# A change to a kernel

A Trainium2 kernel in Tile. Each change is traced through the code before it is run; then its result is given, and at the end why.

## The inputs

From the reference program:

~~~python
D_MODEL = 1024
BATCH = 1
SEQ = 512
DEPTH = 1
DEC_BATCH = 8
DEC_SEQ = 8
PAST_LEN = 1024
PAGE_SIZE = 128
ATTN_GROUPS = ((128, 1), (512, 4), (2048, 16))
N_GROUPS = 3
HEADS_PER_GROUP = 4
ATTN_HEAD_DIM = 128
N_ATTN_HEADS = N_GROUPS * HEADS_PER_GROUP
ATTN_QKV_W = N_ATTN_HEADS * ATTN_HEAD_DIM
ATTN_OUT_W = HEADS_PER_GROUP * ATTN_HEAD_DIM
BAND_BLOCK = 128
HG_EXPAND = 128
HG_HEADS = D_MODEL // HG_EXPAND
HG_DK = HG_EXPAND
HG_DV = D_MODEL // HG_HEADS
HG_W = HG_HEADS * HG_DK
HG_CHUNK = 64
D_FF = 4 * D_MODEL
SPLITS = [ATTN_QKV_W, 2 * ATTN_QKV_W, 3 * ATTN_QKV_W,
          3 * ATTN_QKV_W + HG_W, 3 * ATTN_QKV_W + 2 * HG_W, 3 * ATTN_QKV_W + 3 * HG_W,
          3 * ATTN_QKV_W + 4 * HG_W, 3 * ATTN_QKV_W + 4 * HG_W + D_MODEL]
N_IN = 3 * ATTN_QKV_W + 4 * HG_W + 2 * D_MODEL
DN_ALPHA = (2 * DEPTH) ** 0.25
DN_BETA = (8 * DEPTH) ** -0.25
LN_EPS = 1e-5
RMS_EPS = 1e-6
kernel_name = "hybrid_dilated_attn_hgrn2_decoder_step"
F32 = jnp.float32
~~~

The reference program's inputs, by name, type and shape:

~~~text
x_prompt: float32 [1, 512, 1024]
x_sample: float32 [8, 8, 1024]
c_prompt: float32 [1, 1024]
c_sample: float32 [8, 1024]
cache_kv_w128: float32 [1, 8, 128, 2, 4, 128]
cache_kv_w512: float32 [1, 8, 512, 2, 4, 128]
cache_kv_w2048: float32 [1, 8, 1024, 2, 4, 128]
state_hgrn: float32 [1, 8, 8, 128, 128]
w_ada: float32 [1, 1024, 6144]
b_ada: float32 [1, 6144]
w_in: float32 [1, 1024, 10752]
lb_param: float32 [2, 1024]
hg_norm_w: float32 [1, 128]
w_branch_a: float32 [1, 512, 1024]
w_branch_b: float32 [1, 1024, 1024]
w_out: float32 [1, 1024, 1024]
ln1_g: float32 [1, 1024]
ln1_b: float32 [1, 1024]
w_up: float32 [1, 1024, 4096]
b_up: float32 [1, 4096]
w_down: float32 [1, 4096, 1024]
b_down: float32 [1, 1024]
ln2_g: float32 [1, 1024]
ln2_b: float32 [1, 1024]
~~~

## The kernel

This version passes the check below. Parts that the changes do not touch are left out, as marked.

~~~python
import math
from collections import deque
from contextlib import ExitStack
import numpy as np
import concourse.bass as bass
import concourse.tile as tile
from concourse import mybir
from concourse._compat import with_exitstack
F32 = mybir.dt.float32
F32R = mybir.dt.float32r
U8 = mybir.dt.uint8
AF = mybir.ActivationFunctionType
OP = mybir.AluOpType
AX = mybir.AxisListType
D = 1024
KT = D // 128
NP = 512
NB = 8
NTK = 8
NS = NB * NTK
NT = NP + NS
HF = NT // 2
NH = 4
DIL = (1, 4, 16)
CACHE = (128, 512, 1024)
NEG = -1.0e30
ALPHA = 2.0 ** 0.25
LN_EPS = 1e-5
RMS_EPS = 1e-6
QSCALE = 128.0 ** -0.5
SLOPES = (2.0 ** (-8.0 * np.arange(1, 13, dtype=np.float32) / 12)).astype(np.float32).reshape(3, 4)
C_ID, C_M0, C_M1, C_M2, C_SBC, C_SBN, C_BM, C_END = 0, 128, 384, 512, 640, 1024, 1384, 1392
LEVELS = (0, 1, 2, 4, 8, 16, 32, 64)
ROWS = {"b_ada": 0, "b_up": 48, "ln1_g": 80, "ln1_b": 88, "b_down": 96, "lb_param": 104, "hg_norm_w": 120}
def shape_constants():
# ... lines 36 to 43 left out
    for g in range(3):
        for p in range(128):
# ... lines 46 to 61 left out
            for t2 in range(NTK):
                d = t - t2
                if d >= 0 and d % DIL[g] == 0:
                    row[56 + t2] = -sl * np.float32(d)
            c[p, C_SBN + g * 120:C_SBN + (g + 1) * 120] = row
    for p in range(NS):
        c[p, C_BM + p // NTK] = 1.0
    m = np.zeros((128, 8, 128), np.float32)
    for n, h in enumerate(LEVELS):
        if h == 0:
            m[:, n] = i == j
# ... lines 73 to 75 left out
class Side:
    def __init__(self, lanes):
        self.lanes = {n: deque() for n in lanes}
        self.ready = {n: 0.0 for n in lanes}
        self.turn = deque(lanes)
        self.now = 0.0
        self.credit = 0.0
    def add(self, lane, gen):
        self.lanes[lane].append(gen)
    def busy(self, lanes=None):
        return any(self.lanes[n] for n in (lanes or self.lanes))
    def run(self, n):
        try:
            c, d = next(self.lanes[n][0])
        except StopIteration:
            self.lanes[n].popleft()
            return
        self.now += c
        self.credit -= c
        self.ready[n] = self.now + d
    def pump(self, main, rho):
        self.now += main
        self.credit = min(self.credit + main * rho, 2500.0)
        for _ in range(len(self.turn)):
            n = self.turn[0]
            self.turn.rotate(-1)
            if self.credit > 0 and self.lanes[n] and self.ready[n] <= self.now:
                self.run(n)
    def drain(self, lanes=None, until=None):
        names = [n for n in self.turn if lanes is None or n in lanes]
        while any(self.lanes[n] for n in names) and not (until and until()):
            n = min((n for n in names if self.lanes[n]), key=lambda n: self.ready[n])
            self.now = max(self.now, self.ready[n])
            self.run(n)
@with_exitstack
def decoder_step(ctx, tc, I, O):
    nc = tc.nc
    consts = ctx.enter_context(tc.tile_pool(name="consts", bufs=1))
    pages = ctx.enter_context(tc.tile_pool(name="pages", bufs=76))
    small = ctx.enter_context(tc.tile_pool(name="small", bufs=2))
    dram = ctx.enter_context(tc.tile_pool(name="dram", bufs=1, space=bass.MemoryType.DRAM))
    psum = ctx.enter_context(tc.tile_pool(name="psum", bufs=2, space=bass.MemoryType.PSUM))
    ctx.enter_context(tc.manual_schedule())
    V, A, G, PE, SP = nc.vector, nc.scalar, nc.gpsimd, nc.tensor, nc.sync
    side = Side(("p", "s0", "s1", "r"))
    def page(shape, name, dtype=F32):
        return pages.tile(shape, dtype, name=name, tag="page")
    def bank(shape, tag, bufs=2):
        return psum.tile(shape, F32, name=tag, tag=tag, bufs=bufs)
    def tiny(shape, name, bufs=2):
        return small.tile(shape, F32, name=name, tag=name, bufs=bufs)
    V_ADA, V_BUP, V_L1G, V_L1B, V_BD, V_HN = (ROWS[n] for n in ("b_ada", "b_up", "ln1_g", "ln1_b", "b_down", "hg_norm_w"))
    ctile = consts.tile([72, 128], F32, name="ctile")
    SP.dma_start(ctile, I["c_rows"])
    cst = consts.tile([128, C_END], F32, name="cst")
    SP.dma_start(cst, I["cst"])
    ident = cst[:, C_ID:C_ID + 128]
    vecs = consts.tile([128, 128], F32, name="vecs")
    SP.dma_start(vecs, I["rows"])
    xtm = []
    for b in range(5):
        rows = 128 if b < 4 else NS
        ps_ = []
        for e in range(2):
            t = page([128, 512], "xtm")
            src = I["x_prompt"][0, b * 128:(b + 1) * 128] if b < 4 else I["x_sample"].rearrange("b t d -> (b t) d")
            SP.dma_start(t[:rows], src[:, e * 512:(e + 1) * 512])
            ps_.append(t)
        xtm.append(ps_)
    lm = consts.tile([128, 8, 128], U8, name="lm")
    ones_s = consts.tile([128, 32], F32, name="ones_s")
    G.memset(ones_s, 1.0 / D)
    comb = consts.tile([128, 128], F32, name="comb")
    G.memset(comb, 1.0 / 32)
    epsl = consts.tile([128, 1], F32, name="epsl")
    G.memset(epsl, LN_EPS)
    epsr = consts.tile([128, 1], F32, name="epsr")
    G.memset(epsr, RMS_EPS)
    units = []
    def unit(src, row0, nk, col0, W, blocks):
        units.append(dict(src=src, row0=row0, nk=nk, col0=col0, W=W, blocks=blocks, pages=None))
    load_q = deque()
    live_pages = [0]
    NW = [32]
    def load_more():
        while load_q:
            u, k0 = load_q[0]
            if live_pages[0] + 1 > NW[0]:
                return
            load_q.popleft()
            kk = 512 // u["W"]
            t = page([128, kk, u["W"]], "wraw")
            r0 = u["row0"] + k0 * 128
            SP.dma_start(t, u["src"][r0:r0 + kk * 128, u["col0"]:u["col0"] + u["W"]].rearrange("(k p) n -> p k n", p=128))
            u.setdefault("pg", {})
            for q in range(kk):
                u["pg"][k0 + q] = t[:, q, :]
            live_pages[0] += 1
    def split(u, j):
        if u.get("plain"):
            return
        nk = u["nk"]
        load_more()
        u.setdefault("w", {})
        hi = [page([128, 4, 128], "whi", F32R) for _ in range(nk // 4)]
        lo = [page([128, 4, 128], "wlo", F32R) for _ in range(nk // 4)]
        kk = 512 // u["W"]
        for k in range(0, nk, kk):
            if kk == 1:
                srcs = [(u["pg"][k][:, j * 128:(j + 1) * 128], hi[k // 4][:, k % 4], lo[k // 4][:, k % 4])]
            else:
                srcs = [(u["pg"][k + q][:, j * 128:(j + 1) * 128], hi[k // 4][:, (k + q) % 4], lo[k // 4][:, (k + q) % 4])
                        for q in range(kk)]
            for s, a, b in srcs:
                A.activation(a, s, AF.Copy)
                V.tensor_sub(b, s, a)
        u["w"][j] = (hi, lo)
        if j == len(u["blocks"]) - 1:
            live_pages[0] -= nk * u["W"] // 512
            load_more()
    rho = [0.65]
    def mm_part(w, nk, xs, h, ps, ks):
        hi, lo = w
        seq = [(hi, 0), (hi, 1), (lo, 0)]
        n = 0
        for k in ks:
            for m, (ww, xi) in enumerate(seq):
                PE.matmul(ps, ww[k // 4][:, k % 4], xs[xi][k][:, h * HF:(h + 1) * HF],
                          start=(k == 0 and m == 0), stop=(k == nk - 1 and m == 2))
                n += 1
                if n % 8 == 0 and n < 3 * len(ks):
                    side.pump(8 * 123.0, rho[0])
    def mm_half(w, nk, xs, h, ps):
        mm_part(w, nk, xs, h, ps, range(nk))
    def run_block(u, j):
        blk = u["blocks"][j]
        for h in range(2):
            ps = bank([128, HF], "lin")
            mm_half(u["w"][j], u["nk"], blk["x"], h, ps)
            blk["evac"](h, ps)
            side.pump(8 * 123.0, rho[0])
        u["w"].pop(j)
        if blk.get("after"):
            blk["after"]()
    def hv(t, h):
        return t[:, h * HF:(h + 1) * HF]
    cT = consts.tile([128, KT, 32], F32, name="cT")
    G.memset(cT, 0.0)
    csg = consts.tile([72, 128], F32, name="csg")
    A.activation(csg, ctile, AF.Sigmoid)
# ... lines 226 to 228 left out
    PE.transpose(pv[:, 0:128], vecs, ident)
    V.tensor_copy(cT[:, :, 0:9], pv[:, 128:200].rearrange("p (k n) -> p k n", n=9))
    vT = consts.tile([128, 128], F32, name="vT")
    V.tensor_copy(vT, pv[:, 0:128])
    def vcol(off, k):
        return vT[:, off + k:off + k + 1]
    lbt = consts.tile([128, 4, 8], F32, name="lbt")
    lb0, lb1 = (vT[:, ROWS["lb_param"] + 8 * e:ROWS["lb_param"] + 8 * e + 8] for e in range(2))
    V.tensor_max(lbt[:, 0], lb0, lb1)
    V.tensor_sub(lbt[:, 1], lb0, lbt[:, 0])
    V.tensor_sub(lbt[:, 2], lb1, lbt[:, 0])
    A.activation(lbt[:, 1:3], lbt[:, 1:3], AF.Exp)
    V.tensor_add(lbt[:, 3], lbt[:, 1], lbt[:, 2])
    V.reciprocal(lbt[:, 3], lbt[:, 3])
    V.tensor_mul(lbt[:, 0], lbt[:, 1], lbt[:, 3])
    V.tensor_scalar(lbt[:, 1], lbt[:, 0], -1.0, 1.0, op0=OP.mult, op1=OP.add)
    mod = consts.tile([128, 48, 9], F32, name="mod")
    def ada_unit(s):
        u = dict(src=I["w_ada"][0], row0=0, nk=8, col0=s * 512, W=512, blocks=[None], plain=True, s=s)
        units.append(u)
    def run_ada(u):
        s = u["s"]
        load_more()
        pa = bank([128, 512], "tr")
        for k in range(KT):
            q = k % 4
            PE.matmul(pa[32 * q:32 * q + 32], cT[:, k], u["pg"][k], start=(k < 4), stop=(k >= 4), skip_group_check=True)
        live_pages[0] -= 8
        load_more()
        ma = page([128, 512], "moda")
        A.activation(ma, pa, AF.Copy)
        pm = bank([128, 4, 128], "tr")
        for jj in range(4):
            PE.transpose(pm[:, jj], ma[:, jj * 128:(jj + 1) * 128], ident)
        c0 = s * 4
        mt = tiny([128, 4, 9], "mt")
        m = mod[:, c0:c0 + 4]
        V.tensor_copy(mt, pm[:, :, 0:9])
        for q in range(1, 4):
            V.tensor_add(mt, mt, pm[:, :, 32 * q:32 * q + 9])
        V.tensor_add(m, mt, vT[:, c0:c0 + 4, None].to_broadcast([128, 4, 9]))
        if s in (2, 3, 8, 9):
            V.tensor_scalar(m, m, 1.0, None, op0=OP.add)
    def mcol(part, k):
        return mod[:, part * 8 + k, 0:1]
    def msam(part, k):
        return mod[:, part * 8 + k, 1:9][:, :, None].to_broadcast([128, NB, NTK])
    def sm(ap):
        return ap.rearrange("p (b t) -> p b t", t=NTK)
    w_in = I["w_in"][0]
    QKV = 1536
# ... lines 280 to 284 left out
    Hg_hi, Hg_lo = [None] * 8, [None] * 8
    Mg_hi, Mg_lo = [None] * 8, [None] * 8
    qs = [consts.tile([128, NH, NS], F32, name=f"qs{g}") for g in range(2)]
    ks = [consts.tile([128, NH, NS], F32, name=f"ks{g}") for g in range(2)]
    vs = [consts.tile([128, NH, NS], F32, name=f"vs{g}") for g in range(2)]
    vns = [None, None]
    Qf = [consts.tile([128, NH, 32], F32, name=f"Qf{i}") for i in range(2)]
# ... lines 292 to 294 left out
    stat_p = consts.tile([128, 3, 4, 2, NH], F32, name="stat_p")
    stat_s = consts.tile([128, 3, 2, NB], F32, name="stat_s")
    G.memset(stat_s, 0.0)
    osc = [dram.tile([NH, NP, 128], F32, name=f"osc{g}") for g in range(2)]
    ssc = [dram.tile([NP, 8], F32, name=f"ssc{g}") for g in range(2)]
    xsc = dram.tile([KT, 128, NT], F32, name="xsc")
    ssam = dram.tile([3, NB, 128, 128], F32, name="ssam")
# ... lines 302 to 309 left out
    def toks(t, g, c):
        return t[:, c * 128:(c + 1) * 128] if g == 0 else t[:, c:NP:4]
    def tokens_out(g, kv, tm, h):
        dst = out_p[g][0, 0, :, kv, h, :]
        if g == 0:
            G.dma_start(dst, tm[:, 3])
        else:
            G.dma_start(dst.rearrange("(i r) d -> i r d", r=4), tm)
    def prompt_att(g, h):
        q, k, v = qt.pop((g, h)), kt_.pop((g, h)), vt.pop((g, h))
        sl = float(SLOPES[g, h])
        Mx = cst[:, cmask[g]:cmask[g] + (256 if g == 0 else 128)]
# ... lines 322 to 324 left out
        vtm = page([128, 4, 128], "vtm")
        A.activation(vtm, vp, AF.Copy)
        yield 436, 0
        kp = bank([128, 4, 128], "tr")
# ... lines 329 to 341 left out
        if g == 0:
            P = [page([128, 2, 256], "P") for _ in range(2)]
            sp = bank([128, 2, 256], "att")
            PE.matmul(sp[:, 0, 128:256], q[:, 0:128], k[:, 0:128], start=True, stop=True)
            PE.matmul(sp[:, 1], q[:, 128:256], k[:, 0:256], start=True, stop=True)
            V.scalar_tensor_tensor(P[0][:, 0, 128:], Mx[:, 128:], sl, sp[:, 0, 128:], op0=OP.mult, op1=OP.add)
            V.scalar_tensor_tensor(P[0][:, 1], Mx, sl, sp[:, 1], op0=OP.mult, op1=OP.add)
            yield 640, 0
            sp = bank([128, 2, 256], "att")
            PE.matmul(sp[:, 0], q[:, 256:384], k[:, 128:384], start=True, stop=True)
            PE.matmul(sp[:, 1], q[:, 384:512], k[:, 256:512], start=True, stop=True)
            V.scalar_tensor_tensor(P[1], Mx[:, None, :].to_broadcast([128, 2, 256]), sl, sp, op0=OP.mult, op1=OP.add)
            V.tensor_reduce(nm[:, 0:1], P[0][:, 0, 128:], axis=AX.X, op=OP.max)
# ... lines 355 to 357 left out
        else:
            P = page([128, 4, 128], "P")
            sp = bank([128, 4, 128], "att")
            for c in range(4):
                PE.matmul(sp[:, c], toks(q, g, c), toks(k, g, c), start=True, stop=True)
            V.scalar_tensor_tensor(P, Mx[:, None, :].to_broadcast([128, 4, 128]), sl, sp, op0=OP.mult, op1=OP.add)
            V.tensor_reduce(nm, P, axis=AX.X, op=OP.max)
# ... lines 365 to 376 left out
        PT = []
        for a in range(0, len(pairs), 4):
            n = min(4, len(pairs) - a)
            tp = bank([128, 4, 128], "tr")
            for b in range(n):
                PE.transpose(tp[:, b], pairs[a + b][2], ident)
            t = page([128, 4, 128], "PT")
            A.activation(t[:, :n], tp[:, :n], AF.Copy)
            PT += [t[:, b] for b in range(n)]
            yield 109 * n, 800
        op = bank([128, 4, 128], "att")
        for n, (c, kc, _) in enumerate(pairs):
            first = n == 0 or pairs[n - 1][0] != c
            last = n == len(pairs) - 1 or pairs[n + 1][0] != c
            PE.matmul(op[:, c], PT[n], vtm[:, kc], start=first, stop=last)
        ot = page([128, 4, 128], "Op")
        V.tensor_copy(ot, op)
        yield 218 * len(pairs), 0
        if g == 0:
            O0[h] = ot
# ... lines 397 to 402 left out
        if att_done[0] == 12:
            side.add("p", prompt_merge())
    def merge_weights(st, n):
        w = tiny([128, 3, n], f"mw{n}")
        t = tiny([128, 2, n], f"mt{n}")
        M, L = t[:, 0], t[:, 1]
        V.tensor_tensor(M, st[:, 0, 0], st[:, 1, 0], op=OP.min)
        V.tensor_tensor(M, M, st[:, 2, 0], op=OP.min)
        for g in range(3):
            V.tensor_sub(w[:, g], M, st[:, g, 0])
# ... lines 413 to 421 left out
    def prompt_merge():
# ... lines 423 to 426 left out
        for g in (1, 2):
            sg = tiny([128, 4, 8], "sgl")
            SP.dma_start(sg, ssc[g - 1].rearrange("(c i) x -> i c x", i=128))
            sgs.append(sg)
        def load(h):
            og = [O0[h]]
            for g in (1, 2):
                t = page([128, 4, 128], "og")
                SP.dma_start(t, osc[g - 1][h].rearrange("(c i) d -> i c d", i=128))
                og.append(t)
            return og
# ... lines 438 to 460 left out
    def attn_page(h):
        if attn[h] is None:
            attn[h] = page([128, NT], "attn")
        return attn[h]
    def kv_load(g, b, r):
        src, dst = cache_in[g][0, b], out_s[g][0, b]
        tiles = page([128, 512], "kvK"), page([128, 512], "kvV")
# ... lines 468 to 481 left out
    def new_out(g):
        base = CACHE[g] - (8 if g < 2 else 0)
        vns[g % 2] = page([NS, NH * 128], "vns")
        for x, (src, dst) in enumerate(((ks[g % 2], page([NS, NH * 128], "kns")), (vs[g % 2], vns[g % 2]))):
            tp = bank([64, NH, 128], "tr")
            for h in range(NH):
                PE.transpose(tp[:, h], src[:, h], ident)
            V.tensor_copy(dst, tp.rearrange("p h d -> p (h d)"))
            G.dma_start(out_s[g][0, :, base:base + 8, x].rearrange("b t h d -> b t (h d)"), dst)
    def sample_att(g, lane):
# ... lines 492 to 494 left out
        loaded = {}
        def load():
            if todo:
                b, r = todo.popleft()
                loaded[b, r] = kv_load(g, b, r)
# ... lines 500 to 504 left out
        for _ in range(ahead_n):
# ... lines 506 to 508 left out
        qf, qm, pm = Qf[lane], Qm[lane], Pm[lane]
        def spread(dst, src):
            if g == 0:
                V.tensor_copy(dst[:, :, 0, 0:8], src)
                return
            step = 33 if g == 1 else 34
            for u in range(2):
                off = 4 * u if g == 1 else u
                V.tensor_copy(dst.rearrange("p h r t -> p h (r t)")[:, :, off:off + 3 * step + 1:step],
                              src[:, :, 4 * u:4 * u + 4] if g == 1 else src[:, :, u:8:2])
# ... lines 519 to 598 left out
    def q_block(g, h):
        t = page([128, NT], "qT")
        qt[g, h] = t
        if g == 0 and h == 0:
            side.drain(("s0", "s1"), lambda: sam_done[0] >= 2)
        def evac(hf, ps):
            A.activation(hv(t, hf), ps, AF.Copy, scale=QSCALE)
            if hf:
                V.tensor_copy(qs[g % 2][:, h], t[:, NP:NT])
        return dict(x=u_x, evac=evac)
    def lazy(maker):
        st = {}
        def evac(hf, ps):
            if not hf:
                st["b"] = maker()
            st["b"]["evac"](hf, ps)
        def after():
            if st["b"].get("after"):
                st["b"]["after"]()
        return dict(x=u_x, evac=evac, after=after)
    def k_block(g, h):
        t = page([128, NT], "kT")
        kt_[g, h] = t
        def evac(hf, ps):
            V.tensor_copy(hv(t, hf), ps)
            if hf:
                V.tensor_copy(ks[g % 2][:, h], t[:, NP:NT])
        return dict(evac=evac)
# ... lines 627 to 629 left out
        def evac(hf, ps):
            A.activation(hv(t, hf), ps, AF.Copy)
            if hf:
                V.tensor_copy(vs[g % 2][:, h], t[:, NP:NT])
        def after():
            side.add("p", prompt_att(g, h))
            if h == NH - 1:
                side.add("s0", sample_att(g, 0))
                side.add("s1", sample_att(g, 1))
        return dict(evac=evac, after=after)
    def bind(f, *a):
        return lazy(lambda: f(*a))
# ... lines 642 to 654 left out
    Asam = [consts.tile([64, 64], F32, name=f"Asam{i}") for i in range(2)]
    qrm = [consts.tile([128, NB, 32], F32, name=f"qrm{i}") for i in range(2)]
    for t in Asam + qrm:
        G.memset(t, 0.0)
    msq = consts.tile([128, 8, 5], F32, name="msq")
    G.memset(msq, 1.0)
    rstd = consts.tile([128, 8, 5], F32, name="rstd")
    oraw = {}
    hg_done = [0]
    def hq_block(h):
        t = page([128, NT], "hq")
        sg = page([128, NT], "sig")
        hq[h] = t
        def evac(hf, ps):
            A.activation(hv(sg, hf), ps, AF.Sigmoid)
            V.tensor_mul(hv(t, hf), ps, hv(sg, hf))
        return dict(evac=evac)
    def hf_block(h):
        t = page([128, NT], "hf")
        k = page([128, NT], "hk")
        hf_[h], hk[h] = t, k
        def evac(hf, ps):
            A.activation(hv(t, hf), ps, AF.Sigmoid)
            if hf:
                V.tensor_scalar(t, t, lbt[:, 1, h:h + 1], lbt[:, 0, h:h + 1], op0=OP.mult, op1=OP.add)
                V.tensor_scalar(k, t, -1.0, 1.0, op0=OP.mult, op1=OP.add)
        return dict(evac=evac)
    def hi_block(h):
        t = page([128, NT], "hv")
        hvv[h] = t
        def evac(hf, ps):
            A.activation(hv(t, hf), ps, AF.Copy)
        def after():
            side.add("p", hgrn(h))
        return dict(evac=evac, after=after)
    def ho_block(h):
        t = page([128, NT], "hso")
        sg = page([128, NT], "sig")
        hso[h] = t
        def evac(hf, ps):
            A.activation(hv(sg, hf), ps, AF.Sigmoid)
            V.tensor_mul(hv(t, hf), ps, hv(sg, hf))
        return dict(evac=evac)
    def s0_load(h):
        t = [page([128, 4, 128], "S0") for _ in range(2)]
        for e in range(2):
            SP.dma_start(t[e], I["state_hgrn"][0, 4 * e:4 * e + 4, h].rearrange("b k v -> k b v"))
        return t
    S0n = {}
    def hgrn(h):
# ... lines 705 to 713 left out
        T = page([128, NT], "T")
# ... lines 715 to 730 left out
        vsm = tiny([64, 128], "vsm")
        A.activation(vsm, vp, AF.Copy)
        yield 545, 0
        vm = [page([64, 4, 128], "vm") for _ in range(2)]
        for e in range(2):
            G.tensor_mul(vm[e], vsm[:, None, :].to_broadcast([64, 4, 128]),
                         cst[0:64, C_BM + 4 * e:C_BM + 4 * e + 4, None].to_broadcast([64, 4, 128]))
        for n, lv in enumerate(LEVELS):
            qq = q if lv == 0 else qr
            ap_ = bank([128, 4, 128], "att")
            for c in range(4):
                PE.matmul(ap_[:, c], k[:, c * 128:(c + 1) * 128], qq[:, c * 128:(c + 1) * 128], start=True, stop=True)
            cost = 872
            if lv <= 4:
                sA = bank([64, 64], "tr")
                PE.matmul(sA, k[:, NP:NT], qq[:, NP:NT], start=True, stop=True)
                cost += 213
            if lv:
# ... lines 749 to 763 left out
        ktm = page([128, 4, 128], "hktm")
        A.activation(ktm, kp, AF.Copy)
        kp = bank([64, 128], "tr")
        PE.transpose(kp, k[:, NP:NT], ident)
        ksm = tiny([64, 128], "ksm")
        A.activation(ksm, kp, AF.Copy)
        yield 545, 900
        for e in range(2):
# ... lines 772 to 774 left out
        for c in range(4):
            PE.matmul(sp[:, c], ktm[:, c], vtm[:, c], start=True, stop=True)
        S = page([128, 4, 128], "S")
        V.tensor_copy(S[:, 0], sp[:, 0])
# ... lines 779 to 783 left out
        for c in range(4):
            PE.matmul(op[:, c], a[:, c], vtm[:, c], start=True, stop=(c == 0))
            if c:
                PE.matmul(op[:, c], qr[:, c * 128:(c + 1) * 128], S[:, c - 1], start=False, stop=True)
        ot = page([128, 4, 128], "Oh")
        V.tensor_copy(ot, op)
# ... lines 790 to 793 left out
        os_ = bank([64, 128], "tr")
        PE.matmul(os_, asm, vsm, start=True, stop=False, skip_group_check=True)
        for b in range(NB):
            e = b // 4
            PE.matmul(os_[32 * e:32 * e + 32], qz[:, b], S0[e][:, b % 4], start=False, stop=(b % 4 == 3), skip_group_check=True)
        ots = tiny([64, 128], "Ohs", 4)
        V.tensor_copy(ots, os_)
# ... lines 801 to 803 left out
        for e in range(2):
            np_ = bank([128, 4, 128], "att")
            PE.matmul(np_, ksm, vm[e].rearrange("p b v -> p (b v)"), start=True, stop=True)
            t8 = Tl[8][:, 64 + 4 * e:64 + 4 * e + 4]
            G.tensor_mul(S0[e], S0[e], t8[:, :, None].to_broadcast([128, 4, 128]))
# ... lines 809 to 814 left out
        if hg_done[0] % 2 == 0:
            side.add("r", hgrn_out(h - 1, h))
    def hgrn_out(h0, h1):
        n = h1 - h0 + 1
# ... lines 819 to 821 left out
        for h in range(h0, h1 + 1):
            ot, ots = oraw.pop(h)
            so = hso.pop(h)
            G.tensor_mul(ot, ot, rstd[:, h, 0:4, None].to_broadcast([128, 4, 128]))
            G.tensor_scalar(ots, ots, rstd[0:64, h, 4:5], None, op0=OP.mult)
# ... lines 827 to 844 left out
    GA, GB = 8704, 9728
    sga, sgb, mra = {}, {}, {}
    def gate_block(n, d, nm):
        t = page([128, NT], nm)
        d[n] = t
        def evac(hf, ps):
            A.activation(hv(t, hf), ps, AF.Sigmoid)
        return dict(evac=evac)
    def exact_parts(src, hi, lo, k, nm):
        hi[k] = page([128, NT], nm + "h", F32R)
        lo[k] = page([128, NT], nm + "l", F32R)
        A.activation(hi[k], src, AF.Copy)
        V.tensor_sub(lo[k], src, hi[k])
    def ba_block(n):
        t = sga[n]
        def evac(hf, ps):
            V.tensor_mul(hv(t, hf), ps, hv(t, hf))
        return dict(evac=evac)
    def bb_block(n):
        ta, tb = sga.pop(n), sgb.pop(n)
        def evac(hf, ps):
            V.tensor_mul(hv(tb, hf), ps, hv(tb, hf))
            G.tensor_add(hv(tb, hf), hv(tb, hf), hv(ta, hf))
            if hf:
                exact_parts(tb, Mg_hi, Mg_lo, n, "mg")
        return dict(evac=evac)
    def before_branches():
        side.drain()
        for h in range(NH):
            exact_parts(attn[h], At_hi, At_lo, h, "at")
        for h in range(8):
            exact_parts(hgF[h], Hg_hi, Hg_lo, h, "hg")
    first = True
    for n0 in (0, 4):
        unit(w_in, 0, 8, GA + n0 * 128, 512, [bind(gate_block, n0 + i, sga, "ga") for i in range(4)])
# ... lines 880 to 888 left out
        for x in bl:
            x["x"] = (Hg_hi, Hg_lo)
        unit(I["w_branch_b"][0], 0, 8, n0 * 128, 512, bl)
    n_front = len(units)
    for n0 in (0, 4):
        unit(I["w_out"][0], 0, 8, n0 * 128, 512, [None] * 4)
    for qd in range(4):
        for n0 in (0, 4):
            unit(I["w_up"][0], 0, 8, (qd * 8 + n0) * 128, 512, [None] * 4)
        for n0 in (0, 4):
            unit(I["w_down"][0], qd * 1024, 8, n0 * 128, 512, [None] * 4)
    for u in units:
        for k0 in range(0, u["nk"], 512 // u["W"]):
            load_q.append((u, k0))
    load_more()
    xT = []
    def x_transposed(k0):
        xsp = bank([128, 4, NS], "ss")
        for k in range(k0, k0 + 4):
            PE.transpose(xsp[:, k - k0], xtm[4][k // 4][0:64, (k % 4) * 128:(k % 4 + 1) * 128], ident[0:64, 0:64])
        for k in range(k0, k0 + 4):
            xp = bank([128, 4, 128], "tr")
            for b in range(4):
                PE.transpose(xp[:, b], xtm[b][k // 4][:, (k % 4) * 128:(k % 4 + 1) * 128], ident)
            t = page([128, NT], "xT")
            xT.append(t)
            A.activation(t[:, 0:NP], xp.rearrange("p a b -> p (a b)"), AF.Copy)
            V.tensor_copy(t[:, NP:NT], xsp[:, k - k0])
    def affine(dst, src, part_sc, part_sh, k, half=None):
        lo_, hi_ = (0, NT) if half is None else (half * HF, (half + 1) * HF)
        e = min(hi_, NP)
        V.tensor_scalar(dst[:, lo_:e], src[:, lo_:e], mcol(part_sc, k), mcol(part_sh, k), op0=OP.mult, op1=OP.add)
        if hi_ > NP:
            V.tensor_mul(sm(dst[:, NP:NT]), sm(src[:, NP:NT]), msam(part_sc, k))
            V.tensor_add(sm(dst[:, NP:NT]), sm(dst[:, NP:NT]), msam(part_sh, k))
    flat = [(u, j) for u in units[:n_front] for j in range(len(u["blocks"]))]
    n_run = 0
    done_split = set()
    def ahead(i):
        while i < len(flat):
            u, j = flat[i]
            if u.get("plain"):
                i += 1
                load_more()
                if i < len(flat) and len(flat[i][0].get("pg", {})) < flat[i][0]["nk"]:
                    return
                continue
            if (id(u), j) not in done_split:
                done_split.add((id(u), j))
                split(u, j)
            return
    def make_u(k0):
        for k in range(k0, k0 + 4):
            t = page([128, NT], "u32")
            affine(t, xT[k], 1, 0, k)
            exact_parts(t, U_hi, U_lo, k, "u")
    run_ada(units[0])
    run_ada(units[1])
    x_transposed(0)
    make_u(0)
    x_transposed(4)
    u0 = units[2]
    early = {}
    for j in range(2):
        done_split.add((id(u0), j))
        split(u0, j)
        for h in range(2):
            early[j, h] = bank([128, HF], "lin" if j == 0 else "att")
            mm_part(u0["w"][j], 8, u_x, h, early[j, h], range(4))
    run_ada(units[3])
    run_ada(units[4])
    make_u(4)
    NW[0] = 12
    ahead(6)
    for j in range(2):
        for h in range(2):
            mm_part(u0["w"][j], 8, u_x, h, early[j, h], range(4, 8))
            u0["blocks"][j]["evac"](h, early[j, h])
        u0["w"].pop(j)
    for k in range(KT):
        SP.dma_start(xsc[k], xT[k])
    for i, (u, j) in enumerate(flat):
        if i < 6:
            continue
        if u.get("plain"):
            run_ada(u)
            continue
        ahead(i)
        ahead(i + 1)
        blk = u["blocks"][j]
        if blk.get("before"):
            blk["before"]()
        run_block(u, j)
        n_run += 1
        if n_run == 4:
            for e in range(2):
                t = page([128, 4, 128], "lmf")
                SP.dma_start(t, I["lmask"][:, 4 * e:4 * e + 4])
                G.tensor_copy(lm[:, 4 * e:4 * e + 4], t)
    side.drain()
    def blocks_of(us):
        return [(u, j) for u in us for j in range(4)]
    def split_once(u, j):
        if j not in u.setdefault("split", set()):
            u["split"].add(j)
            split(u, j)
    def halves_apart(blocks, xs, evac, between=None):
        split_once(*blocks[0])
        for h in range(2):
            for n, (u, j) in enumerate(blocks):
                if h == 0 and n + 1 < len(blocks):
                    split_once(*blocks[n + 1])
                ps = bank([128, HF], "lin")
                mm_half(u["w"][j], 8, xs, h, ps)
                evac(n, h, ps)
                if h:
                    u["w"].pop(j)
                side.pump(8 * 123.0, rho[0])
            if h == 0 and between:
                between()
    def gated(dst, ps, hf, part, k):
        d = hv(dst, hf)
        e = HF if hf == 0 else NP - HF
        V.scalar_tensor_tensor(d[:, 0:e], ps[:, 0:e], mcol(part, k), d[:, 0:e], op0=OP.mult, op1=OP.add)
        if hf:
            t = tiny([128, NS], "gs")
            V.tensor_mul(sm(t), sm(ps[:, e:HF]), msam(part, k))
            V.tensor_add(d[:, e:HF], d[:, e:HF], t)
    def ln1_gains():
        for k in range(KT):
            V.tensor_scalar(g2m[:, k], mod[:, 32 + k], vcol(V_L1G, k), None, op0=OP.mult)
            V.tensor_scalar(b2m[:, k], mod[:, 32 + k], vcol(V_L1B, k), None, op0=OP.mult)
        V.tensor_add(b2m, b2m, mod[:, 24:32])
    def layer_norm_1(h):
        def total(src):
            pa = bank([128, HF], "ss")
            for k in range(KT):
                q = k % 4
                PE.matmul(pa[32 * q:32 * q + 32], ones_s, src(k), start=(k < 4), stop=(k >= 4),
                          skip_group_check=True)
            t = page([128, HF], "lns")
            A.activation(t, pa, AF.Copy)
            return t
        def spread_sum(t):
            pb = bank([128, HF], "ss")
            PE.matmul(pb, comb, t, start=True, stop=True)
            return pb
        t = total(lambda k: hv(hT[k], h))
        yield 1200, 900
        pb = spread_sum(t)
        sq = [page([128, 2, HF], "sq") for _ in range(4)]
        for k in range(KT):
            V.tensor_sub(hv(hT[k], h), hv(hT[k], h), pb)
            A.activation(sq[k // 2][:, k % 2], hv(hT[k], h), AF.Square)
        yield 500, 4000
        t = total(lambda k: sq[k // 2][:, k % 2])
        yield 1200, 900
        pb = spread_sum(t)
        rs = page([128, HF], "lnr")
        A.activation(rs, pb, AF.Sqrt, bias=epsl)
        V.reciprocal(rs, rs)
        yield 500, 0
        e = HF if h == 0 else NP - HF
        us = {}
        for i in range(KT + 2):
            if i < KT:
                V.tensor_mul(hv(hT[i], h), hv(hT[i], h), rs)
            k = i - 1
            if 0 <= k < KT:
                t = hv(hT[k], h)
                u = us[k] = page([128, HF], "u2t")
                V.tensor_scalar(u[:, 0:e], t[:, 0:e], g2m[:, k, 0:1], b2m[:, k, 0:1], op0=OP.mult, op1=OP.add)
                if h:
                    V.tensor_mul(sm(u[:, e:HF]), sm(t[:, e:HF]), g2m[:, k, 1:9, None].to_broadcast([128, NB, NTK]))
                    V.tensor_add(sm(u[:, e:HF]), sm(u[:, e:HF]), b2m[:, k, 1:9, None].to_broadcast([128, NB, NTK]))
                else:
                    U2_hi[k] = page([128, NT], "u2h", F32R)
                    U2_lo[k] = page([128, NT], "u2l", F32R)
                A.activation(hv(U2_hi[k], h), u, AF.Copy)
                A.activation(t, t, AF.Identity, scale=vcol(V_L1G, k), bias=vcol(V_L1B, k))
            k = i - 2
            if 0 <= k:
                V.tensor_sub(hv(U2_lo[k], h), us.pop(k), hv(U2_hi[k], h))
            yield 0, 0
    wo = units[n_front:n_front + 2]
    mlp = units[n_front + 2:]
    rho[0] = 0.6
    hT = []
    g2m = consts.tile([128, KT, 9], F32, name="g2m")
    b2m = consts.tile([128, KT, 9], F32, name="b2m")
    ln1_gains()
    for k in range(KT):
        t = page([128, NT], "hT")
        SP.dma_start(t, xsc[k])
        A.activation(t, t, AF.Copy, scale=ALPHA)
        hT.append(t)
    U2_hi, U2_lo = [None] * 8, [None] * 8
    halves_apart(blocks_of(wo), (Mg_hi, Mg_lo), lambda n, h, ps: gated(hT[n], ps, h, 2, n),
                 lambda: side.add("p", layer_norm_1(0)))
    side.drain()
    side.add("p", layer_norm_1(1))
    acc = [None] * 8
    Hd = [[None] * 8, [None] * 8]
    def up_evac(qd, n):
        def evac(hf, ps):
            if Hd[0][n] is None or not hf:
                Hd[0][n] = page([128, NT], "hdh", F32R)
                Hd[1][n] = page([128, NT], "hdl", F32R)
            t = page([128, HF], "rel")
            A.activation(t, ps, AF.Relu, bias=vcol(V_BUP, qd * 8 + n))
            G.tensor_mul(t, t, t)
            A.activation(hv(Hd[0][n], hf), t, AF.Copy)
            V.tensor_sub(hv(Hd[1][n], hf), t, hv(Hd[0][n], hf))
        return evac
    def half(u, j, xs, h, evac):
        ps = bank([128, HF], "lin")
        mm_half(u["w"][j], 8, xs, h, ps)
        evac(h, ps)
        side.pump(8 * 123.0, rho[0])
    U2 = (U2_hi, U2_lo)
    up0 = [up_evac(0, n) for n in range(4)]
    halves_apart(blocks_of(mlp[0:1]), U2, lambda n, h, ps: up0[n](h, ps), side.drain)
    def down_evac(qd, n):
        def evac(hf, ps):
            if qd == 0:
                if not hf:
                    acc[n] = page([128, NT], "acc")
                A.activation(hv(acc[n], hf), ps, AF.Identity, bias=vcol(V_BD, n))
                A.activation(hv(hT[n], hf), hv(hT[n], hf), AF.Copy, scale=ALPHA)
            else:
                V.tensor_add(hv(acc[n], hf), ps, hv(acc[n], hf))
                if qd == 2:
                    gated(hT[n], hv(acc[n], hf), hf, 5, n)
        return evac
    seq = []
    for qd in range(4):
        for n in range(8):
            if qd == 0 and n < 4:
                continue
            seq.append((mlp[qd * 4 + n // 4], n % 4, U2, up_evac(qd, n)))
        if qd < 3:
            for n in range(8):
                seq.append((mlp[qd * 4 + 2 + n // 4], n % 4, (Hd[0], Hd[1]), down_evac(qd, n)))
    direct = deque((b, x) for b in range(NB) for x in range(4))
    def copy_rows():
        if direct:
            b, x = direct.popleft()
            o = out_s[2][0, b, 0:1024].rearrange("(m s) x h d -> m s (x h d)", s=16)
            i = cache_in[2][0, b].rearrange("(m s) x h d -> m s (x h d)", s=16)
            G.dma_start(o[16 * x:16 * x + 16, 8:16], i[16 * x:16 * x + 16, 8:16])
    split(*seq[0][:2])
    for i, (u, j, xs, ev) in enumerate(seq):
        if i + 1 < len(seq):
            split(*seq[i + 1][:2])
        if i >= 8:
            copy_rows()
        for h in range(2):
            half(u, j, xs, h, ev)
        u["w"].pop(j)
    TT = 96
    lgb = [[page([128, 512], "lgb") for _ in range(2)] for _ in range(2)]
    for x, nm in enumerate(("ln2_g", "ln2_b")):
        for e in range(2):
            SP.dma_start(lgb[x][e][0:TT], bass.AP(tensor=I[nm].tensor, offset=I[nm].offset + 512 * e, ap=[[0, TT], [1, 512]]))
    ysam = O[1].rearrange("b t d -> (b t) d")
    Y = {}
    st2 = {}
    def last_evac(n, h, ps):
        gated(hT[n], ps, h, 5, n)
        if n == 0:
            Y[h] = [[page([128, 512], "Y") for _ in range(2)] for _ in range(3)]
            st2[h] = tiny([TT, 3, 8, 6], "st2")
        side.add("p" if h == 0 else "s0", tokens_major(n, h))
    def tokens_major(n, h):
        tp = bank([TT, 3, 128], "tr")
        for q in range(3):
            PE.transpose(tp[:, q], hT[n][:, h * HF + q * TT:h * HF + (q + 1) * TT], ident)
        for q in range(3):
            y = Y[h][q][n // 4][0:TT, (n % 4) * 128:(n % 4 + 1) * 128]
            if q == 1:
                V.tensor_copy(y, tp[:, q])
            else:
                A.activation(y, tp[:, q], AF.Copy)
        for q in range(3):
            V.bn_stats(st2[h][:, q, n], Y[h][q][n // 4][0:TT, (n % 4) * 128:(n % 4 + 1) * 128])
        yield 330, 0
        if n == 7:
            mv = tiny([TT, 3, 2], "mv")
            rs = tiny([TT, 2, 3], "rs")
            for q in range(3):
                V.bn_aggr(mv[:, q], st2[h][:, q])
            A.activation(rs[:, 0], mv[:, :, 1], AF.Sqrt, bias=epsl[0:TT])
            V.reciprocal(rs[:, 0], rs[:, 0])
            V.scalar_tensor_tensor(rs[:, 1], mv[:, :, 0], -1.0, rs[:, 0], op0=OP.mult, op1=OP.mult)
            yield 0, 0
            for q in range(3):
                for e in range(2):
                    y = Y[h][q][e][0:TT]
                    A.activation(y, y, AF.Identity, scale=rs[:, 0, q:q + 1], bias=rs[:, 1, q:q + 1])
                    V.tensor_mul(y, y, lgb[0][e][0:TT])
                    (V if e else G).tensor_add(y, y, lgb[1][e][0:TT])
                    t0 = h * HF + q * TT
                    n0 = max(0, min(TT, NP - t0))
                    if n0:
                        SP.dma_start(O[0][0, t0:t0 + n0, e * 512:(e + 1) * 512], y[0:n0])
                    if n0 < TT:
                        SP.dma_start(ysam[:, e * 512:(e + 1) * 512], y[n0:TT])
                yield 0, 0
    halves_apart(blocks_of(mlp[14:16]), (Hd[0], Hd[1]), last_evac)
    side.drain()
_INS = ["x_prompt", "x_sample", "c_prompt", "c_sample", "cache_kv_w128", "cache_kv_w512", "cache_kv_w2048",
        "state_hgrn", "w_ada", "b_ada", "w_in", "lb_param", "hg_norm_w", "w_branch_a", "w_branch_b", "w_out",
        "ln1_g", "ln1_b", "w_up", "b_up", "w_down", "b_down", "ln2_g", "ln2_b"]
_OUTS = [(1, 512, 1024), (8, 8, 1024), (1, 1, 128, 2, 4, 128), (1, 1, 512, 2, 4, 128), (1, 1, 512, 2, 4, 128),
         (1, 1, 8, 128, 128), (1, 8, 128, 2, 4, 128), (1, 8, 512, 2, 4, 128), (1, 8, 1032, 2, 4, 128),
         (1, 8, 8, 128, 128)]
def laid_out(inputs):
    a = {n: np.ascontiguousarray(inputs[n]) for n in _INS if n not in ROWS and not n.startswith("c_")}
    rows = [np.asarray(inputs[n]).reshape(-1, 128) for n in ROWS]
    rows.append(np.zeros((128 - sum(len(r) for r in rows), 128), np.float32))
    a["rows"] = np.concatenate(rows)
    c = np.concatenate([np.asarray(inputs["c_prompt"]), np.asarray(inputs["c_sample"])])
    a["c_rows"] = np.ascontiguousarray(c.reshape(9, KT, 128).transpose(1, 0, 2)).reshape(72, 128)
    a["cst"], a["lmask"] = shape_constants()
    return a
def kernel(**inputs):
    import concourse.bacc as _bacc
    from concourse.bass_utils import run_bass_kernel_spmd as _run
    nc = _bacc.Bacc("TRN2", target_bir_lowering=False, num_devices=1)
    arrays = laid_out(inputs)
    ins = {n: nc.dram_tensor(f"in_{n}_dram", a.shape, mybir.dt.from_np(a.dtype), kind="ExternalInput").ap()
           for n, a in arrays.items()}
    outs = [nc.dram_tensor(f"out_{i}_dram", s, F32, kind="ExternalOutput").ap() for i, s in enumerate(_OUTS)]
    with tile.TileContext(nc) as tc:
        decoder_step(tc, ins, outs)
    res = _run(nc, [{f"in_{n}_dram": a for n, a in arrays.items()}], core_ids=[0])
    return tuple(res.results[0][f"out_{i}_dram"] for i in range(len(_OUTS)))
~~~

## The check

Each version is built for the chip and then run in the instruction-level simulator with its race detector on. The run must end, and the outputs must be finite and agree with the reference within bounds. A version can fail by a data race, a semaphore race, a deadlock, NaN or inf, wrong values, a read of memory that it has not written, or a refusal by the build. The simulator fills memory that was never written with NaN and refuses most reads of bytes that still belong to an earlier tile. Tile gives a tile its slot at its first write; tiles of one tag take their slots in the order in which the code first writes them, while other ready work may be reordered; a deadlock over slots is found when the kernel is built. The race detector takes semaphore waits and drains, with what follows from them, as order. Queue order serves between TensorE's matmuls and transposes, except in the row-tile case below; on another engine it does not order a compute instruction's write after an earlier compute instruction's read, whatever the distance. It also counts as data races, when nothing orders them, two engines on one PSUM bank and 32-partition quadrant, reads included; two matmuls from different row tiles of one tiling mode into one bank and quadrant; and two Pool instructions in which different Q7 cores both read or both write the same 16 partitions, the cores being counted from each operand's start partition. A wait on an engine's compute instruction covers its earlier compute instructions. Most reads of SBUF or PSUM bytes last written under another tensor's name are refused, padding included.

## Change 1, to the kernel above

~~~diff
--- before.py
+++ after.py
@@ -111,7 +111,8 @@
 def decoder_step(ctx, tc, I, O):
     nc = tc.nc
     consts = ctx.enter_context(tc.tile_pool(name="consts", bufs=1))
-    pages = ctx.enter_context(tc.tile_pool(name="pages", bufs=76))
+    pages = ctx.enter_context(tc.tile_pool(name="pages", bufs=61))
+    raw = ctx.enter_context(tc.tile_pool(name="raw", bufs=4))
     small = ctx.enter_context(tc.tile_pool(name="small", bufs=2))
     dram = ctx.enter_context(tc.tile_pool(name="dram", bufs=1, space=bass.MemoryType.DRAM))
     psum = ctx.enter_context(tc.tile_pool(name="psum", bufs=2, space=bass.MemoryType.PSUM))
@@ -153,46 +154,40 @@
     G.memset(epsr, RMS_EPS)
     units = []
     def unit(src, row0, nk, col0, W, blocks):
-        units.append(dict(src=src, row0=row0, nk=nk, col0=col0, W=W, blocks=blocks, pages=None))
+        units.append(dict(src=src, row0=row0, nk=nk, col0=col0, W=W, blocks=blocks, slots=[], w={}))
     load_q = deque()
-    live_pages = [0]
-    NW = [32]
+    live = [0]
+    NRAW = 4
     def load_more():
-        while load_q:
-            u, k0 = load_q[0]
-            if live_pages[0] + 1 > NW[0]:
-                return
-            load_q.popleft()
-            kk = 512 // u["W"]
-            t = page([128, kk, u["W"]], "wraw")
+        while load_q and live[0] < NRAW:
+            u, k0 = load_q.popleft()
+            W = u["W"]
+            kk = min(2048 // W, u["nk"] - k0)
+            t = raw.tile([128, kk, W], F32, name="wraw", tag="wraw")
             r0 = u["row0"] + k0 * 128
-            SP.dma_start(t, u["src"][r0:r0 + kk * 128, u["col0"]:u["col0"] + u["W"]].rearrange("(k p) n -> p k n", p=128))
-            u.setdefault("pg", {})
-            for q in range(kk):
-                u["pg"][k0 + q] = t[:, q, :]
-            live_pages[0] += 1
+            SP.dma_start(t, u["src"][r0:r0 + kk * 128, u["col0"]:u["col0"] + W].rearrange("(k p) n -> p k n", p=128))
+            u["slots"].append((k0, kk, t))
+            live[0] += 1
+    def loaded(u):
+        return sum(kk for _, kk, _ in u["slots"]) == u["nk"]
+    def weights_done(u):
+        live[0] -= len(u["slots"])
+        load_more()
     def split(u, j):
-        if u.get("plain"):
-            return
         nk = u["nk"]
         load_more()
-        u.setdefault("w", {})
+        assert loaded(u)
         hi = [page([128, 4, 128], "whi", F32R) for _ in range(nk // 4)]
         lo = [page([128, 4, 128], "wlo", F32R) for _ in range(nk // 4)]
-        kk = 512 // u["W"]
-        for k in range(0, nk, kk):
-            if kk == 1:
-                srcs = [(u["pg"][k][:, j * 128:(j + 1) * 128], hi[k // 4][:, k % 4], lo[k // 4][:, k % 4])]
-            else:
-                srcs = [(u["pg"][k + q][:, j * 128:(j + 1) * 128], hi[k // 4][:, (k + q) % 4], lo[k // 4][:, (k + q) % 4])
-                        for q in range(kk)]
-            for s, a, b in srcs:
-                A.activation(a, s, AF.Copy)
-                V.tensor_sub(b, s, a)
+        for k0, kk, t in u["slots"]:
+            for k in range(0, kk, 4):
+                src = t[:, k:k + 4, j * 128:(j + 1) * 128]
+                a, b = hi[(k0 + k) // 4], lo[(k0 + k) // 4]
+                A.activation(a, src, AF.Copy)
+                V.tensor_sub(b, src, a)
         u["w"][j] = (hi, lo)
         if j == len(u["blocks"]) - 1:
-            live_pages[0] -= nk * u["W"] // 512
-            load_more()
+            weights_done(u)
     rho = [0.65]
     def mm_part(w, nk, xs, h, ps, ks):
         hi, lo = w
@@ -244,17 +239,18 @@
     V.tensor_scalar(lbt[:, 1], lbt[:, 0], -1.0, 1.0, op0=OP.mult, op1=OP.add)
     mod = consts.tile([128, 48, 9], F32, name="mod")
     def ada_unit(s):
-        u = dict(src=I["w_ada"][0], row0=0, nk=8, col0=s * 512, W=512, blocks=[None], plain=True, s=s)
+        u = dict(src=I["w_ada"][0], row0=0, nk=8, col0=s * 512, W=512, blocks=[None], slots=[], w={}, plain=True, s=s)
         units.append(u)
     def run_ada(u):
         s = u["s"]
         load_more()
+        assert loaded(u)
+        wk = {k0 + k: t[:, k] for k0, kk, t in u["slots"] for k in range(kk)}
         pa = bank([128, 512], "tr")
         for k in range(KT):
             q = k % 4
-            PE.matmul(pa[32 * q:32 * q + 32], cT[:, k], u["pg"][k], start=(k < 4), stop=(k >= 4), skip_group_check=True)
-        live_pages[0] -= 8
-        load_more()
+            PE.matmul(pa[32 * q:32 * q + 32], cT[:, k], wk[k], start=(k < 4), stop=(k >= 4), skip_group_check=True)
+        weights_done(u)
         ma = page([128, 512], "moda")
         A.activation(ma, pa, AF.Copy)
         pm = bank([128, 4, 128], "tr")
@@ -898,7 +894,7 @@
         for n0 in (0, 4):
             unit(I["w_down"][0], qd * 1024, 8, n0 * 128, 512, [None] * 4)
     for u in units:
-        for k0 in range(0, u["nk"], 512 // u["W"]):
+        for k0 in range(0, u["nk"], 2048 // u["W"]):
             load_q.append((u, k0))
     load_more()
     xT = []
@@ -930,7 +926,7 @@
             if u.get("plain"):
                 i += 1
                 load_more()
-                if i < len(flat) and len(flat[i][0].get("pg", {})) < flat[i][0]["nk"]:
+                if i < len(flat) and not loaded(flat[i][0]):
                     return
                 continue
             if (id(u), j) not in done_split:
@@ -958,7 +954,6 @@
     run_ada(units[3])
     run_ada(units[4])
     make_u(4)
-    NW[0] = 12
     ahead(6)
     for j in range(2):
         for h in range(2):
@@ -992,20 +987,23 @@
         if j not in u.setdefault("split", set()):
             u["split"].add(j)
             split(u, j)
-    def halves_apart(blocks, xs, evac, between=None):
+    def halves_apart(blocks, xs, evac, apart, between=None):
+        m = len(blocks) - apart
+        order = [(n, h) for n in range(m) for h in range(2)]
+        order += [(n, h) for h in range(2) for n in range(m, len(blocks))]
         split_once(*blocks[0])
-        for h in range(2):
-            for n, (u, j) in enumerate(blocks):
-                if h == 0 and n + 1 < len(blocks):
-                    split_once(*blocks[n + 1])
-                ps = bank([128, HF], "lin")
-                mm_half(u["w"][j], 8, xs, h, ps)
-                evac(n, h, ps)
-                if h:
-                    u["w"].pop(j)
-                side.pump(8 * 123.0, rho[0])
-            if h == 0 and between:
+        for n, h in order:
+            u, j = blocks[n]
+            if h == 0 and n + 1 < len(blocks):
+                split_once(*blocks[n + 1])
+            if between and (n, h) == (m, 1):
                 between()
+            ps = bank([128, HF], "lin")
+            mm_half(u["w"][j], 8, xs, h, ps)
+            evac(n, h, ps)
+            if h:
+                u["w"].pop(j)
+            side.pump(8 * 123.0, rho[0])
     def gated(dst, ps, hf, part, k):
         d = hv(dst, hf)
         e = HF if hf == 0 else NP - HF
@@ -1083,7 +1081,7 @@
         A.activation(t, t, AF.Copy, scale=ALPHA)
         hT.append(t)
     U2_hi, U2_lo = [None] * 8, [None] * 8
-    halves_apart(blocks_of(wo), (Mg_hi, Mg_lo), lambda n, h, ps: gated(hT[n], ps, h, 2, n),
+    halves_apart(blocks_of(wo), (Mg_hi, Mg_lo), lambda n, h, ps: gated(hT[n], ps, h, 2, n), 6,
                  lambda: side.add("p", layer_norm_1(0)))
     side.drain()
     side.add("p", layer_norm_1(1))
@@ -1107,7 +1105,7 @@
         side.pump(8 * 123.0, rho[0])
     U2 = (U2_hi, U2_lo)
     up0 = [up_evac(0, n) for n in range(4)]
-    halves_apart(blocks_of(mlp[0:1]), U2, lambda n, h, ps: up0[n](h, ps), side.drain)
+    halves_apart(blocks_of(mlp[0:1]), U2, lambda n, h, ps: up0[n](h, ps), 4, side.drain)
     def down_evac(qd, n):
         def evac(hf, ps):
             if qd == 0:
@@ -1155,7 +1153,7 @@
     st2 = {}
     def last_evac(n, h, ps):
         gated(hT[n], ps, h, 5, n)
-        if n == 0:
+        if h not in Y:
             Y[h] = [[page([128, 512], "Y") for _ in range(2)] for _ in range(3)]
             st2[h] = tiny([TT, 3, 8, 6], "st2")
         side.add("p" if h == 0 else "s0", tokens_major(n, h))
@@ -1194,7 +1192,7 @@
                     if n0 < TT:
                         SP.dma_start(ysam[:, e * 512:(e + 1) * 512], y[n0:TT])
                 yield 0, 0
-    halves_apart(blocks_of(mlp[14:16]), (Hd[0], Hd[1]), last_evac)
+    halves_apart(blocks_of(mlp[14:16]), (Hd[0], Hd[1]), last_evac, 3)
     side.drain()
 _INS = ["x_prompt", "x_sample", "c_prompt", "c_sample", "cache_kv_w128", "cache_kv_w512", "cache_kv_w2048",
         "state_hgrn", "w_ada", "b_ada", "w_in", "lb_param", "hg_norm_w", "w_branch_a", "w_branch_b", "w_out",
~~~

### Trace

1. The diff, in order.
- `pages` goes from 76 to 61 bufs. A pool `raw` with 4 bufs is added.
- `unit`, `load_more`, `loaded` and `weights_done` replace the page counter `live_pages`/`NW` with `live` and `NRAW = 4`. Tag `wraw` now holds up to [128, 2048/W, W].
- `split` handles four k-tiles per instruction.
- `ada_unit`/`run_ada` read `wk[k]`.
- The `load_q` step becomes `2048 // W`.
- `ahead` tests `loaded`. `NW[0] = 12` goes.
- `halves_apart` gets `apart` (6, 4, 3) and a new block order.
- `last_evac` allocates `Y[h]` when `h not in Y`.

2. SBUF space. The largest page is [128, 576] F32, 2304 bytes. Before: 76 * 2304 = 175104. After: 61 * 2304 = 140544, plus raw 4 * 8192 = 32768, giving 173312. That is smaller by 1792 bytes, so space closes.

3. Shapes of a raw tile. With W=512, kk = 4 and the tile takes 8192 bytes. The skips `if i < 6` and `ahead(6)` imply that `units[2]` has two blocks: flat entries 0 and 1 are ada, 2 and 3 are u0, 4 and 5 are ada. If its W is 256, kk = min(8, 8) = 8, also 8192 bytes, with one `load_q` entry. For nk=4 and W=512, kk=4. W=128 gives min(16, 8) = 8. The `load_q` step and `kk` agree, so `loaded` reaches `nk` exactly.

4. Can `assert loaded(u)` fire? Start: ada0 holds 2 slots and ada1 holds 2, so live is 4. `run_ada(units[0])` frees 2: u0 (1 slot) and the first half of unit 3 load. After ada1: the second half of unit 3 and the first half of unit 4 load, live 4. Splitting u0 j=1 frees 1, and the second half of unit 4 loads. `run_ada(units[3])` and `[4]` find theirs. In the middle, A's last split frees A. A plain unit takes 2 and the next at most 2. With two plain units in a row, `not loaded(...)` returns, and the later `ahead(i)` runs after both have been freed. In the MLP, units are used in queue order and at most two occupy 4 slots. The assertion holds.

5. Raw slot reuse. Each refill DMA is issued from `weights_done`, after the last split or matmul reading the freed tiles has been traced. Tile orders the write after those readers. At most four tiles are live, so this pool has no cycle.

6. `split` operands. `src = t[:, k:k + 4, j * 128:(j + 1) * 128]` is [128, 4, 128], and `hi[(k0 + k) // 4]` is [128, 4, 128]. For kk=4, k0=4 this writes hi[1]; for kk=8, k=0 and 4 write hi[0] and hi[1]. Every k-tile is written before the matmul. ACT and DVE both work SBUF to SBUF, with F32R as before. The values are unchanged.

7. `run_ada`: `wk[k]` is `t[:, k]`, [128, 512], under the tile's own name. The four quadrants and start flags are untouched. `loaded` inside `sample_att` is a local name and does not disturb the outer function.

8. Block order. wo: m=2, giving (0,0),(0,1),(1,0),(1,1), then h=0 for n=2..7, then h=1 for n=2..7. `between` fires at (2,1), when every hT half 0 has been gated. First up unit: m=0, so `between` at (0,1) drains LN(1) before its half is read. Last: m=5, and (0,1) comes before (1,0). Is each block split first? `split_once` of n+1 runs at (n,0), so yes, and pops occur at h=1 only.

9. `Y[0]` is created at (0,0) and `Y[1]` at (0,1). Lane "p" takes h=0 and "s0" takes h=1, each FIFO, so the `n == 7` statistics follow the seven others. `st2`, `mv` and `rs` have two bufs for two halves.

10. Page pressure in the tail. wo: Mg 16 + hT 8 + six blocks 24 = 48. LN(0) adds lns 1, sq 4, lnr 1, about 2 u2t and U2 as weights pop by four, so it stays under 61. Up unit: U2 16 + hT 8 + weights 16 + Hd 8 = 48, plus about 8. Main seq: U2 16 + hT 8 + acc 8 + Hd 16 + two blocks 8 + rel 1 = 57. Last: hT 8 + Hd 16 + lgb 4 + Y 12 + weights 12 = 52. All fit 61.

11. Page pressure in the front. The order of the units for n0=4 is partly left out; if the gates of n0=4 follow the branches of n0=0, then U 16 + At 8 + Hg 16 + Mg 8 = 48, and ga 4 makes 52. At gb block 5, one gb page, its own weights 4, the next weights 4 and its new page give 62, one above 61. Is that a cycle? The new page waits for a slot. The h=1 matmuls of that block do not need this evacuation: tag "lin" has two banks, one per half, and they can free four weight pages once the previous evacuations are done. The next block is alike: the last page of the split for gb 7 would be the 62nd, and the gb 6 matmuls need only their finished weights and the two banks. Ready PE work may go ahead, so the overshoot need not lock; a strict program-order allocator would lock. This stays the open risk.

12. The early phase: xtm 10, xT 8, U 16, weights 8, u32 and the next split 4 give about 47, which fits. The attention and HGRN peaks rest on left-out lines. Non-raw room was at least 76 - 12 = 64 there and is now 61, three fewer.

13. Races: no new engine touches PSUM, and the raw tiles are all Tile-tracked. The lanes take "tr" banks in whole generator steps, so no "tr" bank is held across a yield.

14. Weighing. Values, assertions, raw slots and space all close. The riskiest change is the 61-page pool at the second gate group, closed by the two-bank "lin" tag letting the matmuls release weights. A slot deadlock at build is the leading alternative; the forecast is a pass.

Verdict before the run: it passes the check (chance of passing: 66 in 100).

### Result

The version passed the check.

## Why change 1 passed

A near version deadlocked:

~~~text
DeadlockException: Deadlock detected!
Tile whi_16116 (needed by I-16121, InstActivation from kernel.py::186) is waiting for a slot of tag 'page' of pool 'pages' (bufs=60); all of that tag's slots are held by Y_15922, Y_15923, Y_15924, Y_15925, Y_15926, Y_15927, hT_11278, hT_11281, hT_11284, hT_11287, hT_11290, hT_11293, hT_11296, hT_11299, hdh_15345, hdh_15415, hdh_15489, hdh_15559, hdh_15629, hdh_15699, hdh_15773, hdh_15835, hdl_15346, hdl_15416, hdl_15490, hdl_15560, hdl_15630, hdl_15700, hdl_15774, hdl_15836, lgb_15872, lgb_15873, lgb_15874, lgb_15875, whi_15880, whi_15881, whi_15888, whi_15889, whi_15939, whi_15940, whi_15983, [cut]
[cut]
~~~

From that version to this one (the hunks that bear on the fault; 3 others are left out):

~~~diff
--- before.py
+++ after.py
@@ -112,5 +112,5 @@
     nc = tc.nc
     consts = ctx.enter_context(tc.tile_pool(name="consts", bufs=1))
-    pages = ctx.enter_context(tc.tile_pool(name="pages", bufs=60))
+    pages = ctx.enter_context(tc.tile_pool(name="pages", bufs=61))
     raw = ctx.enter_context(tc.tile_pool(name="raw", bufs=4))
     small = ctx.enter_context(tc.tile_pool(name="small", bufs=2))
@@ -988,18 +988,21 @@
             u["split"].add(j)
             split(u, j)
-    def halves_apart(blocks, xs, evac, between=None):
+    def halves_apart(blocks, xs, evac, apart, between=None):
+        m = len(blocks) - apart
+        order = [(n, h) for n in range(m) for h in range(2)]
+        order += [(n, h) for h in range(2) for n in range(m, len(blocks))]
         split_once(*blocks[0])
-        for h in range(2):
-            for n, (u, j) in enumerate(blocks):
-                if h == 0 and n + 1 < len(blocks):
-                    split_once(*blocks[n + 1])
-                ps = bank([128, HF], "lin")
-                mm_half(u["w"][j], 8, xs, h, ps)
-                evac(n, h, ps)
-                if h:
-                    u["w"].pop(j)
-                side.pump(8 * 123.0, rho[0])
-            if h == 0 and between:
+        for n, h in order:
+            u, j = blocks[n]
+            if h == 0 and n + 1 < len(blocks):
+                split_once(*blocks[n + 1])
+            if between and (n, h) == (m, 1):
                 between()
+            ps = bank([128, HF], "lin")
+            mm_half(u["w"][j], 8, xs, h, ps)
+            evac(n, h, ps)
+            if h:
+                u["w"].pop(j)
+            side.pump(8 * 123.0, rho[0])
     def gated(dst, ps, hf, part, k):
         d = hv(dst, hf)
@@ -1190,5 +1193,5 @@
                         SP.dma_start(ysam[:, e * 512:(e + 1) * 512], y[n0:TT])
                 yield 0, 0
-    halves_apart(blocks_of(mlp[14:16]), (Hd[0], Hd[1]), last_evac)
+    halves_apart(blocks_of(mlp[14:16]), (Hd[0], Hd[1]), last_evac, 3)
     side.drain()
 _INS = ["x_prompt", "x_sample", "c_prompt", "c_sample", "cache_kv_w128", "cache_kv_w512", "cache_kv_w2048",
~~~

In the near version the place that locks is the last `halves_apart`. The deciding rule comes from the task's slot rule and from the message: a page of tag `page` stays taken until its last reader, and a new tile waits for one.

The near version ran all eight blocks at h=0 before any `u["w"].pop(j)`. Its message shows 60 slots, with Y 6, hT 8, hdh 8, hdl 8 and lgb 4, or 34. That leaves 26 for weights at four pages a block: six blocks and two pages of the seventh. The next `whi` would be the 27th, which likely is that block's second `hi`; the held list is cut. The weights held wait for h=1 matmuls, which the code writes after every h=0 block, so the cycle closes.

All eight blocks need 34 + 32 = 66. `Y[1]` does not add to that peak: its pages are first written after block 0's h=1 matmuls, the last readers of that block's four weight pages. The kernel before change 1 had 76 bufs. One extra page would not cover this: 61 is still below 66 (that mixture was not run).

`last_evac, 3` with `order = [(n, h) for n in range(m) for h in range(2)]` runs blocks 0 to 4 at both halves in turn. At most three blocks stay open: hT 8 + Hd 16 + lgb 4 + Y 12 + weights 12 = 52. A build deadlock gives no program.

On a chip. No chip run of this version is shown, and a pass in the simulator leaves that open.

The trace in hindsight. The forecast was right. Step 10 decided it: its last-phase sum of 52 recounts correctly, but it never says that `apart` = 3 holds the weights at 12 instead of 32. The 64 in step 12 holds only once the old raw pages, up to 32 when `NW[0] = 12` was set, had been used down to 12. Step 14 ranked the second gate group as riskiest, while the near run points at the tail. Step 11 rested on left-out unit order and on a guess about PE work going ahead; the pass settles that no lock occurs in the build, not that its 62-page count arises. Steps 3, 4, 12 and 13 also leaned on left-out widths, unit order or generator lines; the pass settles their asserts and slots for this build.

To carry over. When a page pool shrinks and a loop runs all blocks at one half before the other, sum the pages of every block whose weights are not yet released, together with the tiles held beside them, and compare with `bufs` in each phase that uses the loop.
